# A change to a kernel

A Trainium2 kernel in Tile. Each change is traced through the code before it is run; then its result is given, and at the end why.

## The inputs

From the reference program:

~~~python
D_MODEL = 1024
BATCH = 1
SEQ = 256
DEPTH = 2
CHUNK = 64
Q_BLOCK = 128
MLA_HEADS = 8
MLA_NOPE = 64
MLA_ROPE = 32
MLA_V = 64
MLA_Q_RANK = 256
MLA_KV_RANK = 128
ROPE_THETA = 10000.0
CONV_GROUPS = 4
CONV_GROUP_WIDTH = 64
CONV_CH = CONV_GROUPS * CONV_GROUP_WIDTH
CONV_WIDTH = 3
SB_HEADS = 4
SB_HEAD_DIM = 64
SB_WIDTH = SB_HEADS * SB_HEAD_DIM
D_MIX = MLA_HEADS * MLA_V + CONV_CH + SB_WIDTH
IN_SIZES = (MLA_Q_RANK, MLA_KV_RANK, MLA_ROPE,
            CONV_CH, CONV_CH, CONV_CH,
            SB_WIDTH, SB_WIDTH, SB_WIDTH)
IN_COLS = sum(IN_SIZES)
IN_SPLITS = tuple(int(v) for v in np.cumsum(IN_SIZES)[:-1])
PEER_HEADS = 8
PEER_N_KEYS = 128
PEER_N_EXPERTS = PEER_N_KEYS * PEER_N_KEYS
PEER_D_KEY = 256
PEER_HALF = PEER_D_KEY // 2
PEER_TOPK = 16
PEER_TOKEN_BLOCK = 128
LN_EPS = 1e-5
RMS_EPS = 1e-6
DEEPNORM_ALPHA = (2.0 * DEPTH) ** 0.25
DEEPNORM_BETA = (8.0 * DEPTH) ** -0.25
NEG_INF = -1e30
GRID_W = 64
CTX_LEN = 256
HEAD_DIM = 64
N_Q_HEADS = 8
def setup_inputs(seed=0):
    out = dict(first_inputs(seed))
    for name, value in second_inputs(seed + 1).items():
        if name != "x":
            out[name + "_2"] = value
    return out
def setup_inputs(seed=0):
    import zlib
    import numpy as np
    out = dict(_drawn_inputs(seed))
    spreads = {}
    factors = {'q_norm_g': 8.0,
     'kv_norm_g': 8.0,
     'norm_pre_mix_2': 2.801,
     'norm_post_mix_2': 2.749,
     'norm_post_ffn_2': 2.94,
     'sink_2': 64.0}
    for name, (base, spread) in spreads.items():
        noise = np.random.default_rng([zlib.crc32(name.encode()), seed]).standard_normal(out[name].shape)
        drawn = base * np.exp(spread * noise) if base else spread * noise
        out[name] = __import__('jax').numpy.asarray(drawn.astype(out[name].dtype))
    for name, factor in factors.items():
        out[name] = (out[name] * factor).astype(out[name].dtype)
    return out
~~~

## The kernel

This version passes the check below. Parts that the changes do not touch are left out, as marked.

~~~python
import math
from contextlib import ExitStack, contextmanager
from functools import partial
import numpy as np
import concourse.bass as bass
import concourse.tile as tile
from concourse import mybir
from concourse._compat import with_exitstack
import concourse._compat as _compat
def _quiet(msg, *args, **kwargs):
    pass
_compat.warn_once_per_call_stack = _quiet
# ... lines 13 to 22 left out
OP = mybir.AluOpType
# ... lines 24 to 26 left out
S, D, L = 256, 1024, 2
KB = D // 128
# ... lines 29 to 42 left out
def _consts():
    p = np.arange(128)[:, None]
    c = np.arange(128)[None, :]
    cols = []
# ... lines 47 to 59 left out
    ph = np.full((128, 1), math.pi / 2)
# ... lines 61 to 71 left out
    return np.concatenate(cols, axis=1)
def _consts2():
    cols = []
# ... lines 75 to 80 left out
    for nm, m in (("CN", np.cos(ang) / 128.0), ("SN", -np.sin(ang) / 128.0)):
# ... lines 82 to 84 left out
    for nm, m in (("C64", np.cos(a64)), ("S64", np.sin(a64))):
# ... lines 86 to 112 left out
    return np.concatenate(cols, axis=1)
CONST1 = _consts()
CONST2 = _consts2()
def _layout(inp):
# ... lines 117 to 120 left out
    def cols(v, nb):
        return v.reshape(v.shape[:-1] + (nb, 128)).swapaxes(-1, -2)
# ... lines 123 to 142 left out
    small = [cols(g["q_norm_g"], 2), cols(g["kv_norm_g"], 1),
# ... lines 144 to 166 left out
def kernel_body(ctx: ExitStack, tc: tile.TileContext, a: dict, out: bass.AP, upto=99):
    nc = tc.nc
    V, SC, T, G, SP = nc.vector, nc.scalar, nc.tensor, nc.gpsimd, nc.sync
    const = ctx.enter_context(tc.tile_pool(name="const", bufs=1))
    small = ctx.enter_context(tc.tile_pool(name="small", bufs=2))
    ring = ctx.enter_context(tc.tile_pool(name="ring", bufs=3))
    dram = ctx.enter_context(tc.tile_pool(name="dram", bufs=1, space=DRAM))
    RAW, NHL = 5, 5
    def pool(name, side=None):
        return tc.tile_pool(name=name, bufs=1, side=side, reuse_waits="tile")
    PP = [None, {}]
    @contextmanager
    def banks(name, **tags):
        old = list(PP)
        with tc.tile_pool(name="ps_" + name, bufs=1, space=PSUM, reuse_waits="tile") as p:
            PP[:] = [p, tags]
            yield
        PP[:] = old
    def bank(shape, name, tag):
        return PP[0].tile(shape, F32, name=name, tag=tag, bufs=PP[1][tag])
# ... lines 187 to 193 left out
    def x_tile():
        return const.tile([128, 2, D], F32, name="x", tag="x8", bufs=1)
    X = [x_tile()]
    def flat(ap):
        return ap.rearrange("p a b -> p (a b)")
    def bcast_row(ap, n):
        return bass.AP(tensor=ap.tensor, offset=ap.offset, ap=[[0, 128], [1, n]])
    def raw_tile(src, shape):
        r = ring.tile([128] + shape, F32, name="raw", tag="raw", bufs=RAW)
        SP.dma_start(r, src)
        return r
    def split(dst_h, dst_l, src):
        SC.activation(dst_h, src, AF.Copy)
        return V.tensor_tensor(dst_l, src, dst_h, op=OP.subtract).ins
    LAST = [None]
    def wtile(src, shape, cuts=None):
        r = raw_tile(src, shape)
        parts = []
        c0 = 0
        for cut in cuts or [shape[0] // 2] * 2:
            sh = [cut] + shape[1:]
            h = ring.tile([128] + sh, F32R, name="wh", tag="wh", bufs=NHL)
            lo = ring.tile([128] + sh, F32R, name="wl", tag="wl", bufs=NHL)
            LAST[0] = split(h, lo, r[:, c0:c0 + cut])
            parts.append((h, lo))
            c0 += cut
        return parts
    def mm3(o, lh, ll, rh, rl, first, last):
        T.matmul(o, lh, rh, start=first, stop=False)
        T.matmul(o, lh, rl, start=False, stop=False)
        T.matmul(o, ll, rh, start=False, stop=last)
    def gemm_t(o, w, hh, hl, n0, n1):
        for k in range(KB):
            wh, wl = w[k // 4]
            mm3(o, wh[:, k % 4], wl[:, k % 4], hh[:, k, n0:n1], hl[:, k, n0:n1], k == 0, k == KB - 1)
    cT2 = const.tile([128, KB, 2, 16], F32, name="cT2")
    c8 = const.tile([128, 24], F32, name="c8")
    SP.dma_start(c8[:, 0:8], a["c1"])
    SP.dma_start(c8[:, 8:24], a["c2"])
    SC.activation(c8, c8, AF.Silu)
    for i in range(2):
        V.tensor_copy(cT2[:, :, i], c8[:, 8 + 8 * i:16 + 8 * i, None].to_broadcast([128, KB, 16]))
    def cvec(blk, k):
        if blk == 1:
            return c8[:, k:k + 1].to_broadcast([128, 32])
        return cT2[:, k]
# ... lines 240 to 250 stand in the diff
        ps = adabank.tile([128, 512], F32, name="adap", tag="ada")
# ... lines 252 to 258 stand in the diff
                T.matmul(ps[32 * q:32 * q + 32, :], cvec(blk, k), r[q // 2][:, 512 * (q % 2):512 * (q % 2) + 512],
                         start=k == 0, stop=k == KB - 1, skip_group_check=True, tile_position=(0, 32 * q))
            yield
        m = bias
        if add is None:
            V.tensor_tensor(m, ps, bias, op=OP.add)
        else:
            V.scalar_tensor_tensor(m, ps, cst(add), bias, op0=OP.add, op1=OP.add)
        ns = 1 if blk == 1 else 2
        rows = [h for h in range(2) if 2 * pair + h in (2, 5)]
        for s in range(ns):
            for h in rows:
                d = dram.tile([1, 1024], F32, name=f"mod{blk}{l}{pair}{s}")
                SP.dma_start(d.rearrange("a (b n) -> (a b) n", b=2), m[16 * s + 64 * h:64 * h + 64:32, :])
                mods[blk, l, 2 * pair + h, s] = d
        ps = adabank.tile([128, 4, 2, 2, 2, 16], F32, name="adat", tag="ada")
        for c in range(4):
            T.transpose(ps[:, c].rearrange("p a b s i -> p (a b s i)"), m[:, 128 * c:128 * c + 128], ident)
        for s in range(ns):
            for h in range(2):
                if h not in rows:
                    t = mcols[:, NC[0]:NC[0] + 8]
                    NC[0] += 8
                    V.tensor_copy(t.rearrange("p (b c) -> p c b", c=4), ps[:, :, h, :, s, 0])
                    mods[blk, l, 2 * pair + h, s] = t
    def mod_cols(blk, l, part, s=0):
        return mods[blk, l, part, s]
    def mod_row(dst, blk, l, part, s=0):
        SP.dma_start(dst, bcast_row(mods[blk, l, part, s], D))
    class Filler:
        def __init__(self, *gens, tied=False):
            self.gens = list(gens)
            self.debt = 0.0
            self.tied = tied
        def run(self, budget=1e9):
            self.debt += budget
            with tc.issue_after(LAST[0]) if self.tied else ExitStack():
                while self.gens and self.debt > 0:
                    try:
                        self.debt -= next(self.gens[0]) or 1.0
                    except StopIteration:
# ... lines 300 to 322 stand in the diff
        return o
# ... lines 324 to 335 stand in the diff
            if kind == "ln":
                SC.activation(xn[:, c], xt[:, c], AF.Identity, scale=r, bias=nb)
            else:
                V.tensor_scalar(xn[:, c], xt[:, c], r, None, op0=OP.mult)
            pt = bank([128, 4, 128], "hTp", tag)
# ... lines 341 to 343 left out
            for j in range(4):
                k = 4 * h + j
                if j % 2:
                    SC.activation(hf[:, k], pt[:, j], AF.Identity, scale=scc[:, k:k + 1], bias=shc[:, k:k + 1])
                else:
                    V.tensor_scalar(hf[:, k], pt[:, j], scc[:, k:k + 1], shc[:, k:k + 1], op0=OP.mult, op1=OP.add)
            k = slice(4 * h, 4 * h + 4)
            split(hh[:, k, t0:t0 + 128], hl[:, k, t0:t0 + 128], hf[:, k])
    Ttab = const.tile([128, S], F32, name="Ttab")
    Tnat = const.tile([128, 2, 64], F32, name="Tnat")
    def rope_tables():
        with pool("rope") as p:
            pi = p.tile([128, S], I32, name="pi")
            SP.dma_start(pi, bcast_row(a["pos"], S))
            an = p.tile([128, S], F32, name="an")
            V.tensor_copy(an, pi)
            V.tensor_scalar(an, an, cst("invf"), None, op0=OP.mult)
            kk = p.tile([128, S], F32, name="kk")
            V.tensor_scalar(kk, an, 1.0 / TWO_PI, MAGIC, op0=OP.mult, op1=OP.add)
            V.tensor_scalar(kk, kk, MAGIC, None, op0=OP.subtract)
            for c in (C1, C2, C3):
                V.scalar_tensor_tensor(an, kk, -c, an, op0=OP.mult, op1=OP.add)
            V.tensor_scalar(an, an, cst("phase"), None, op0=OP.add)
            V.tensor_scalar(kk, an, math.pi, -TWO_PI, op0=OP.is_gt, op1=OP.mult)
            V.tensor_tensor(an, an, kk, op=OP.add)
            V.tensor_scalar(an, an, math.pi, -math.pi, op0=OP.min, op1=OP.max)
            SC.activation(an, an, AF.Sin)
            V.tensor_scalar(Ttab, an, cst("sign"), None, op0=OP.mult)
            V.memset(Ttab[0:64], 1.0)
            pt = bank([128, 2, 128], "ropep", "m")
# ... lines 374 to 387 stand in the diff
            cw = p.tile([128, 9], F32, name="cw")
# ... lines 389 to 396 stand in the diff
            qln = p.tile([128, 2, 384], F32, name="qln")
            krn = p.tile([128, 2, 128], F32, name="krn")
            V.memset(krn, 0.0)
            proj = {n: p.tile([128, 2, S], F32, name="t" + n) for n in ("sq", "sk", "cb", "cc")}
            ph = sth.enter_context(pool(f"mixh{l}"))
            hh = ph.tile([128, KB, S], F32R, name="hh")
            hl = ph.tile([128, KB, S], F32R, name="hl")
            with pool(f"mixx{l}") as px:
                for tb in range(2):
                    make_hT(px, X[0][:, tb], "ln", sc, sh, hh, hl, 128 * tb, "m")
            pat = sth.enter_context(pool(f"mixa{l}"))
            pn = [[bank([128, 512], f"pn{tb}{c}", "m") for c in range(2)] for tb in range(2)]
            for k in range(KB):
                w = wtile(a["w1n"][l, 128 * k:128 * k + 128, :], [672], (416, 256))
                for tb in range(2):
                    t = slice(128 * tb, 128 * tb + 128)
                    for c, n in enumerate((416, 256)):
                        mm3(pn[tb][c][:, :n], hh[:, k, t], hl[:, k, t], w[c][0][:, :n], w[c][1][:, :n],
                            k == 0, k == KB - 1)
            for tb in range(2):
                pq, pv = pn[tb]
                junk = ph.tile([128, 256], F32, name="junk", bufs=2)
                ss = small.tile([128, 2], F32, name="ss2")
                SC.activation(junk, pq[:, 0:256], AF.Square, accum_out=ss[:, 0:1])
                SC.activation(junk[:, :128], pq[:, 256:384], AF.Square, accum_out=ss[:, 1:2])
                v = small.tile([128, 2], F32, name="ve2")
                V.tensor_scalar(v[:, 0:1], ss[:, 0:1], 1.0 / 256, RMS_EPS, op0=OP.mult, op1=OP.add)
                V.tensor_scalar(v[:, 1:2], ss[:, 1:2], 1.0 / 128, RMS_EPS, op0=OP.mult, op1=OP.add)
                ra = ph.tile([128, 2, 32], F32, name="ra", bufs=2)
# ... lines 426 to 430 left out
                r = power(v)
                V.tensor_scalar(qln[:, tb, 0:256], pq[:, 0:256], r[:, 0:1], None, op0=OP.mult)
                V.tensor_scalar(qln[:, tb, 256:384], pq[:, 256:384], r[:, 1:2], None, op0=OP.mult)
                SC.activation(sbv[:, tb], pv[:, 0:256], AF.Copy)
            order = ("cb", "cc", "ch", "sq", "sk")
            def turned(nm):
                i = 2 * order.index(nm)
# ... lines 438 to 444 stand in the diff
            turned("sq")
            turned("sk")
            wuq = pat.tile([128, 2, 8, 128], F32, name="wuq")
            SP.dma_start(wuq.rearrange("p a h c -> p (a h c)"), a["wuq"][l])
            wukv = pat.tile([128, 1024], F32, name="wukv")
            SP.dma_start(wukv, a["wukv"][l])
            lat = pat.tile([128, 3, S], F32, name="lat")
            kT = pat.tile([128, 8, S], F32, name="kT")
            pt = [bank([128, 2, S], f"latT{i}", "m") for i in range(2)]
# ... lines 454 to 460 left out
            SC.activation(kT[64:128, 0:4], krb, AF.Copy)
# ... lines 462 to 464 left out
            for hp in range(4):
# ... lines 466 to 469 left out
                SC.activation(kT[:64, 2 * hp:2 * hp + 2], ps[:64], AF.Copy)
                ps = bank([128, 2, S], "pq", "m")
# ... lines 472 to 476 left out
            for tb in range(2):
                ps = bank([128, 512], "pv", "m")
                T.matmul(ps, lat[:, 2, 128 * tb:128 * tb + 128], wukv[:, 512:1024], start=True, stop=True)
                SC.activation(vm[:, tb], ps, AF.Copy)
            PT = pat.tile([128, 8, 384], F32, name="PT")
            units = [(0, 0, 128), (0, 4, 128), (1, 0, 256), (1, 2, 256), (1, 4, 256), (1, 6, 256)]
            def soft(qb, hs, nk):
                nh = 512 // nk
# ... lines 485 to 491 stand in the diff
                V.tensor_scalar(mx[:, :nh], mx[:, :nh], -MLA_SCALE, None, op0=OP.mult)
                P = pat.tile([128, 512], F32, name="P", bufs=6).rearrange("p (h k) -> p h k", h=nh)
                sm = small.tile([128, 4], F32, name="sm", bufs=6)
                for j in range(nh):
                    SC.activation(P[:, j], ps[:, j], AF.Exp, scale=MLA_SCALE, bias=mx[:, j:j + 1], accum_out=sm[:, j:j + 1])
# ... lines 497 to 504 left out
            for h in range(4):
                pz = bank([128, 384], "pz", "m")
                r = slice(64 * (h % 2), 64 * (h % 2) + 64)
# ... lines 508 to 552 left out
            for s0 in (0, 128, 256):
                pa = bank([128, 4, 128], "pa", "m")
# ... lines 555 to 572 left out
            with banks(f"o{l}", pm=2), pool(f"mixo{l}") as p:
                rows = p.tile([128, 3, D], F32, name="rows1")
                mod_row(rows[:, 0], 1, l, 2)
                for i in range(2):
                    SP.dma_start(rows[:, 1 + i], bcast_row(a["rows1"][l, i], D))
                pm = [bank([128, 2, 512], f"pm{tb}", "pm") for tb in range(2)]
                korder = (4, 5, 0, 1, 2, 3, 6, 7)
                def out_mm(i, k, tb, w):
                    t = slice(128 * tb, 128 * tb + 128)
                    for n in range(2):
                        mm3(pm[tb][:, n], catH[:, k, t], catL[:, k, t], w[n][0], w[n][1], i == 0, i == KB - 1)
                kept = []
                for i, k in enumerate(korder):
                    w = p.tile([128, 2, 2, 512], F32R, name=f"wok{i}")
                    r = raw_tile(a["wo"][l, 128 * k:128 * k + 128, :], [1024])
                    for n in range(2):
                        split(w[:, n, 0], w[:, n, 1], r[:, 512 * n:512 * n + 512])
                    kept.append((i, k, [(w[:, n, 0], w[:, n, 1]) for n in range(2)]))
# ... lines 591 to 605 stand in the diff
            for tb in range(2):
                make_hT(p, X[0][:, tb], "ln", sc, sh, hh, hl, 128 * tb, "g")
            xd = dram.tile([2, 128, D], F32, name=f"xd{l}")
            for tb in range(2):
                SP.dma_start(xd[tb], X[0][:, tb])
            pk = p.tile([128, 16, 128], F32, name="pk")
            SP.dma_start(flat(pk), a["pk"][l])
# ... lines 613 to 615 left out
            def top16(v, ix, src):
                tmp = p.tile([128, 128], F32, name="ttmp", bufs=2)[:, :src.shape[-1]]
# ... lines 618 to 678 left out
            def top_first(b4, tb):
                for blk in range(4 * b4, 4 * b4 + 4):
                    top16(tk[tb]["v"][:, blk // 2, blk % 2], tk[tb]["ix"][:, blk // 2, blk % 2], s[tb][:, blk])
                    yield 1.0
            def scores(blk, q, pss):
                for tb in range(2):
                    T.matmul(pss[tb][:, blk % 4], q[:, 128 * tb:128 * tb + 128], pk[:, blk], start=True, stop=True)
            fl = Filler(tied=True)
            prev = None
            for b4 in range(4):
                pss = [bank([128, 4, 128], f"pss{tb}", "g") for tb in range(2)]
                for j in range(4):
                    blk = 4 * b4 + j
                    pq = bank([128, S], "pwq", "a")
                    gemm_t(pq, wtile(a["wq"][l, blk], [KB, 128]), hh, hl, 0, S)
                    q = p.tile([128, S], F32, name="pqT", bufs=3)
                    SC.activation(q, pq, AF.Copy)
                    if prev:
# ... lines 697 to 702 stand in the diff
                    SC.activation(s[tb][:, 4 * b4:4 * b4 + 4], pss[tb], AF.Copy)
                    fl.gens.append(top_first(b4, tb))
            gab = const.tile([128, 2, 4, S], F32, name="gab", tag="x8", bufs=1)
            def experts(j):
                ga = gab[:, j // 4 % 2]
                ps = bank([128, 2, S], "pact", "a")
                for c in range(2):
                    gemm_t(ps[:, c], wtile(a["U"][l, j + c], [KB, 128]), hh, hl, 0, S)
                SC.activation(ga[:, j % 4:j % 4 + 2], ps, AF.Gelu)
                if j % 4 == 2:
                    SC.dma_start(spill[:, j - 2:j + 2], ga)
            fl.gens += [stage2(0), stage2(1)]
            j = 0
            while fl.gens:
# ... lines 717 to 730 stand in the diff
                    for i in range(2):
                        c = t + i0 + i
                        if i:
                            V.tensor_scalar(AB[:, 1, i], iota, idxT[:, 1, c:c + 1], idxT[:, 2, c:c + 1], op0=OP.is_equal, op1=OP.mult)
                        else:
                            V.tensor_scalar(AB[:, 1, i], iota, idxT[:, 1, c:c + 1], None, op0=OP.is_equal)
# ... lines 737 to 743 stand in the diff
        while j < 128:
            experts(j)
            fl.run(0.7 * 128 / n)
            j += 2
# ... lines 748 to 796 stand in the diff
            k2 = p0.tile(list(CONST2.shape), F32, name="k2")
            SP.dma_start(k2, a["k2c"])
            xc = p0.tile([128, 2, D], F32, name="xc")
            for tb in range(2):
                SP.dma_start(xc[:, tb], a["ctx"][tb])
            def c2(n):
                return cst(n, k2)
            cosT, sinT = c2("cosT"), c2("sinT")
            sm2 = p0.tile([128, L, 16], F32, name="sm2")
            sink = p0.tile([128, L, 8], F32, name="sinkt")
            for l in range(L):
                SP.dma_start(sm2[:, l], a["small2"][l])
# ... lines 809 to 815 stand in the diff
        def cols(l, s, part, g0, nm):
            gs = p0.tile([128, KB], F32, name=f"{nm}gs{l}{s}")
            V.tensor_tensor(gs, mod_cols(2, l, part + 1, s), sm2[:, l, g0:g0 + 8], op=OP.mult)
            return gs, mod_cols(2, l, part, s)
        def proj_out(p, s, src, nkt, mh, ml, gpart, row, tags=("mix", "gpr", "jk"), keep=None, jkp=None):
            ssq = [small.tile([128, 2], F32, name=f"sq{tb}") for tb in range(2)]
            gpr = p.tile([128, 2, D], F32, name="gpr", tag=tags[1])
            gr, pr = gpr[:, 0], gpr[:, 1]
            SP.dma_start(pr, bcast_row(row, D))
            mod_row(gr, 2, l, gpart, s)
            V.tensor_tensor(gr, gr, pr, op=OP.mult)
            ps = [[bank([128, 512], "po", "m") for tb in range(2)] for n in range(2)]
            def mul(n, kt, tb, w):
                t = slice(128 * tb, 128 * tb + 128)
                for c in range(2):
                    k = 2 * kt + c
                    mm3(ps[n][tb], mh[:, k, t], ml[:, k, t], w[c][0][:, 0], w[c][1][:, 0], k == 0, k == 2 * nkt - 1)
# ... lines 833 to 835 left out
            def tail(tb):
                ss = small.tile([128, 1], F32, name="ss")
# ... lines 838 to 843 left out
            mixs = p.tile([128, 2, 2, 512], F32, name="mix", tag=tags[0])
            for n in range(2):
                ws = []
                for kt in range(nkt):
                    if keep and n:
                        w = keep.tile([128, 2, 2, 512], F32R, name=f"kw{kt}")
                        r = raw_tile(src[n, kt], [2, 512])
                        for c in range(2):
                            split(w[:, c, 0], w[:, c, 1], r[:, c])
                        ws.append([(w[:, c, 0:1], w[:, c, 1:2]) for c in range(2)])
                        continue
                    w = wtile(src[n, kt], [2, 512])
                    for tb in range(2):
                        mul(n, kt, tb, w)
                for tb in range(2):
                    for kt, w in enumerate(ws):
                        mul(n, kt, tb, w)
                    square(n, tb)
# ... lines 862 to 881 stand in the diff
        uT = pq.tile([128, 4, 512 if both else 256], F32, name="uT2")
        vn = pq.tile([128, 4, 128], F32, name="vn2")
        M12 = pq.tile([128, 4, 2, 128], F32, name="M12")
        with pool(f"pp{l}") as p:
            wf = p.tile([128, 256], F32, name="wf")
            SP.dma_start(wf, a["wf2"][l])
            V.memset(M12, 0.0)
            for i, nm in enumerate(("C64", "S64")):
                ps = bank([128, 4, 64], "pM", "m")
                T.matmul(ps, c2(nm), wf, start=True, stop=True)
                for h in range(2):
                    r = slice(64 * h, 64 * h + 64)
                    V.tensor_copy(M12[r, :, i, 64 * h:64 * h + 64], ps[r])
            def project(b, hs):
                w = wtile(a["w2t"][l, b], [KB, 128])
                for s, (hh, hl) in hs.items():
                    ps = bank([128, 256], "pw2", "m")
# ... lines 899 to 910 left out
            def finish(b, s, t, sb):
# ... lines 912 to 917 left out
                for kv in range(2) if b == 4 else (None,):
                    dst = qT[:, b, t] if kv is None else kT[:, kv, t]
                    src = sb
                    if kv is not None:
                        src = bank([128, 256], "pdup", "m")
                        T.matmul(src, c2(f"dup{kv}"), sb, start=True, stop=True)
                    if s == 1:
                        SC.activation(dst, src, AF.Copy)
                        continue
                    pr = bank([128, 256], "prot", "m")
                    T.matmul(pr, c2("rot" if kv is None else f"rotdup{kv}"), sb, start=True, stop=True)
                    r = p.tile([128, 256], F32, name="rt", bufs=3)
                    V.tensor_tensor(r, pr, sinT, op=OP.mult)
                    V.tensor_tensor(dst, src, cosT, op=OP.mult)
# ... lines 932 to 957 stand in the diff
                for qb in range(2):
                    nk = 512 if s == 0 else 256
                    k0 = 512 - nk
                    nkb = nk // 128
                    t0 = 256 * s + 128 * qb
                    po = bank([128, 4, 128], "po", "o")
                    for h2 in range(4):
                        kv = h2 // 2
                        ps = bank([128, 2, 512], "psc", "s")
                        for j in range(2):
                            r = slice(64 * j, 64 * j + 64)
                            T.matmul(ps[:, j, :nk], qT[r, h2, t0:t0 + 128], kT[r, kv, k0:512], start=True, stop=True)
                        if s == 0:
                            c = slice(128 - 128 * qb, 256 - 128 * qb)
                            V.tensor_tensor(ps[:, :, c], ps[:, :, c],
                                            c2(f"mask{qb}")[:, None, :].to_broadcast([128, 2, 128]), op=OP.add)
                        sk = sink[:, 2 * h2:2 * h2 + 2]
# ... lines 975 to 1002 left out
                    split(mh[:, 0:4, 128 * qb:128 * qb + 128], ml[:, 0:4, 128 * qb:128 * qb + 128], po)
                Y = p.tile([128, 2, 4, 2, 128], F32, name="Y")
                for nb in range(2):
                    py = bank([128, 4, 256], "py", "s")
# ... lines 1007 to 1010 left out
                for g2 in range(2):
                    pf = bank([128, 2, 256], "pf", "t")
                    for j in range(2):
                        for i, (nb, cs) in enumerate(((0, 0), (0, 1), (1, 0), (1, 1))):
                            m = c2(("CN", "SN")[cs])[:, 256 * nb:256 * nb + 256]
# ... lines 1016 to 1021 stand in the diff
        order = (1, 0) if both else (0,)
        H, act, fp = {}, {}, {}
        strt = ExitStack()
        stp = ExitStack()
        sto = ExitStack()
        def tops(s, hp):
            H[s] = [hp.tile([128, KB, S], F32R, name=f"f{i}{s}", tag=f"f{i}") for i in range(2)]
            cs = cols(l, s, 3, 8, "f")
            for tb in range(2):
                make_hT(fx, xs[s][:, tb], "rms", cs[0], cs[1], *H[s], 128 * tb, "m", 1)
        if both:
            fh = strt.enter_context(pool(f"ffh{l}", side="right"))
            fx = strt.enter_context(pool(f"ffx{l}", side="right"))
        po = sto.enter_context(pool(f"po{l}", side="right"))
        for s in order:
# ... lines 1037 to 1043 stand in the diff
        tops(order[0], fh)
        fa1 = stp.enter_context(pool(f"ffa{l}"))
        act[order[0]] = [fa1.tile([128, FB, S], F32R, name=f"a{i}") for i in range(2)]
        if both:
            fh0 = stp.enter_context(pool(f"ffg{l}"))
            sta = ExitStack()
            fa0 = sta.enter_context(pool(f"ffb{l}", side="right"))
            act[0] = [fa0.tile([128, FB, S], F32R, name=f"b{i}") for i in range(2)]
        for s in order:
            for f in range(FB):
                pg = bank([128, S], "pg", "m")
                gemm_t(pg, wtile(a["wg"][l, f], [KB, 128]), *H[s], 0, S)
                pu = bank([128, S], "pu", "m")
                gemm_t(pu, wtile(a["wu"][l, f], [KB, 128]), *H[s], 0, S)
                sg = fx.tile([128, S], F32, name="sg", bufs=2)
                SC.activation(sg, pg, AF.Silu)
                V.tensor_tensor(sg, sg, pu, op=OP.mult)
                split(act[s][0][:, f], act[s][1][:, f], sg)
                if s and f == FB - 6:
                    tops(0, fh0)
        nxt = None
        for s in order[::-1]:
            proj_out(fh, s, a["wd"][l], FB // 2, *act[s], 5, a["rows2"][l, 1], ("f0", "f1", "xn"), jkp=fx)
            if both and s == 0:
                sta.close()
# ... lines 1069 to 1100 stand in the diff
    for n, v in arrays.items():
        a[n] = nc.dram_tensor(f"in_{n}_dram", v.shape, mybir.dt.from_np(v.dtype), kind="ExternalInput").ap()
    out = nc.dram_tensor("out_0_dram", (1, S, D), F32, kind="ExternalOutput").ap()
    with tile.TileContext(nc) as tc:
        kernel_body(tc, a, out, upto)
def kernel(**inputs):
    import concourse.bacc as bacc
    from concourse.bass_utils import run_bass_kernel_spmd
# ... lines 1109 to 1113 left out
~~~

## The check

Each version is built for the chip and then run in the instruction-level simulator with its race detector on. The run must end, and the outputs must be finite and agree with the reference within bounds. A version can fail by a data race, a semaphore race, a deadlock, NaN or inf, wrong values, a read of memory that it has not written, or a refusal by the build. The simulator fills memory that was never written with NaN and refuses most reads of bytes that still belong to an earlier tile. Tile gives a tile its slot at its first write; tiles of one tag take their slots in the order in which the code first writes them, while other ready work may be reordered; a deadlock over slots is found when the kernel is built.

## Change 1, to the kernel above

~~~diff
--- before.py
+++ after.py
@@ -240,11 +240,11 @@
     mods = {}
     mcols = const.tile([128, 192], F32, name="mcols")
     NC = [0]
-    def ada(blk, l, pair, rp=None):
+    def ada(blk, l, pair, rp, bufs=4):
         w, b = (a["ada1"], a["adab1"]) if blk == 1 else (a["ada2"], a["adab2"])
         n0 = 2048 * pair
         add = [["addhi", "addhi"], ["addlo", None], ["addall", "addlo"]][pair][blk - 1]
-        bias = ring.tile([128, 512], F32, name="abias", bufs=1)
+        bias = rp.tile([128, 512], F32, name="abias", bufs=1)
         for q in range(4):
             row = b[l, n0 + 512 * q:n0 + 512 * (q + 1)]
             SP.dma_start(bias[32 * q:32 * q + 32], bass.AP(tensor=row.tensor, offset=row.offset, ap=[[0, 32], [1, 512]]))
@@ -252,7 +252,7 @@
         for k in range(KB):
             r = []
             for h in range(2):
-                t = (rp or ring).tile([128, 1024], F32, name="adaw" if rp else "raw", bufs=4 if rp else RAW)
+                t = rp.tile([128, 1024], F32, name="adaw", bufs=bufs)
                 SP.dma_start(t, w[l, 128 * k:128 * k + 128, n0 + 1024 * h:n0 + 1024 * h + 1024])
                 r.append(t)
             for q in range(4):
@@ -300,23 +300,23 @@
                         self.gens.pop(0)
             if not self.gens:
                 self.debt = 0.0
-    def power(var):
-        r = small.tile(list(var.shape), F32, name="rstd", tag=f"rstd{var.shape[-1]}")
+    def power(var, u=""):
+        r = small.tile(list(var.shape), F32, name="rstd", tag=f"rstd{var.shape[-1]}{u}")
         G.tensor_tensor(r, var, cst("half").to_broadcast(list(var.shape)), op=OP.pow)
         return r
-    def ln_stats(xt):
-        st = small.tile([128, 2, 6], F32, name="st")
+    def ln_stats(xt, u=""):
+        st = small.tile([128, 2, 6], F32, name="st" + u)
         for h in range(2):
             V.bn_stats(st[:, h], xt[:, 512 * h:512 * h + 512])
-        mv = small.tile([128, 2], F32, name="mv")
+        mv = small.tile([128, 2], F32, name="mv" + u)
         V.bn_aggr(mv, st)
-        v = small.tile([128, 1], F32, name="ve")
+        v = small.tile([128, 1], F32, name="ve" + u)
         V.tensor_scalar(v, mv[:, 1:2], LN_EPS, None, op0=OP.add)
-        return mv[:, 0:1], power(v)
-    def rms_from(ss, n):
-        v = small.tile([128, 1], F32, name="ve")
+        return mv[:, 0:1], power(v, u)
+    def rms_from(ss, n, u=""):
+        v = small.tile([128, 1], F32, name="ve" + u)
         V.tensor_scalar(v, ss, 1.0 / n, RMS_EPS, op0=OP.mult, op1=OP.add)
-        return power(v)
+        return power(v, u)
     def neg_mul(m, r):
         o = small.tile([128, 1], F32, name="nm")
         V.scalar_tensor_tensor(o, m, -1.0, r, op0=OP.mult, op1=OP.mult)
@@ -324,12 +324,12 @@
     def make_hT(work, xt, kind, scc, shc, hh, hl, t0, tag, bufs=2):
         xn = work.tile([128, D], F32, name="xn", tag="xn", bufs=bufs)
         if kind == "ln":
-            m, r = ln_stats(xt)
+            m, r = ln_stats(xt, "h")
             nb = neg_mul(m, r)
         else:
-            ss = small.tile([128, 1], F32, name="ss")
+            ss = small.tile([128, 1], F32, name="ssh")
             SC.activation(xn, xt, AF.Square, accum_out=ss)
-            r = rms_from(ss, D)
+            r = rms_from(ss, D, "h")
         hf = work.tile([128, KB, 128], F32, name="hf", bufs=bufs)
         for h in range(2):
             c = slice(512 * h, 512 * h + 512)
@@ -374,14 +374,33 @@
             for tb in range(2):
                 T.transpose(pt[:, tb], Ttab[:, 128 * tb:128 * tb + 128], ident)
             V.tensor_copy(Tnat, pt[:, :, 64:128])
-    def resid_ln(w, tb, ps, gate, lg, lb):
-        t = w.tile([128, D], F32, name="rl", bufs=2)
+    def resid_ln(w, tb, ps, gate, lg, lb, t=None):
+        if t is None:
+            t = w.tile([128, D], F32, name="rl", bufs=2)
         V.tensor_tensor(t, flat(ps), gate, op=OP.mult)
         V.scalar_tensor_tensor(t, X[0][:, tb], ALPHA, t, op0=OP.mult, op1=OP.add)
         m, r = ln_stats(t)
         V.scalar_tensor_tensor(t, t, m, lg, op0=OP.subtract, op1=OP.mult)
         V.scalar_tensor_tensor(X[0][:, tb], t, r, lb, op0=OP.mult, op1=OP.add)
+    AHEAD = []
     def mixer(l):
+        sta = ExitStack()
+        ap = sta.enter_context(pool(f"ada{l}"))
+        if l == 0:
+            for tb in range(2):
+                SP.dma_start(X[0][:, tb], a["x"][tb])
+            with banks("first", m=1):
+                rope_tables()
+            Filler(ada(1, 0, 0, ap)).run()
+            ex = Filler(ada(1, 0, 1, ap), ada(1, 0, 2, ap))
+        else:
+            AHEAD[:] = [sta, None]
+            yield
+            yield
+            ex = Filler(ada(1, 1, 1, ap), ada(1, 1, 2, ap))
+            ex.run(9.0)
+            yield
+        pace = len(ex.gens) / 2.0
         stp = ExitStack()
         stp.enter_context(banks(f"m{l}", m=7))
         with pool(f"mix{l}") as p:
@@ -389,8 +408,6 @@
             SP.dma_start(cw, a["small1"][l])
             sh, sc = mod_cols(1, l, 0), mod_cols(1, l, 1)
             sth = ExitStack()
-            adar = sth.enter_context(pool(f"adar{l}", side="right"))
-            ex = Filler(ada(1, l, 1, adar), ada(1, l, 2, adar))
             catH = p.tile([128, KB, S], F32R, name="catH")
             catL = p.tile([128, KB, S], F32R, name="catL")
             sbv = p.tile([128, 2, 256], F32, name="sbv")
@@ -438,7 +455,7 @@
                 ps = bank([128, 2, S], nm, "m")
                 for j in range(2):
                     gemm_t(ps[:, j], wtile(a["w1t"][l, i + j], [KB, 128]), hh, hl, 0, S)
-                    ex.run(1.0)
+                    ex.run(pace)
                 if nm in proj:
                     SC.activation(proj[nm], ps, AF.Copy)
                 return ps
@@ -485,7 +502,7 @@
                 ps = bank([128, nh, nk], "ps", "m")
                 for j in range(nh):
                     T.matmul(ps[:, j], qT[:, hs + j, 128 * qb:128 * qb + 128], kT[:, hs + j, 0:nk], start=True, stop=True)
-                ex.run(1.0)
+                ex.run(pace)
                 V.memset(ps[0:64, :, nk - 64:nk], NEG)
                 mx = small.tile([128, 4], F32, name="mx")
                 V.tensor_reduce(mx[:, :nh], ps, axis=AX.X, op=OP.max)
@@ -591,15 +608,22 @@
                 for tb in range(2):
                     for i, k, w in kept:
                         out_mm(i, k, tb, w)
+                ex = Filler(ada(1, 1, 0, ap) if l == 0 else ada(2, 0, 0, ap))
+                ex.run(8.0)
                 for tb in range(2):
                     resid_ln(p, tb, pm[tb], rows[:, 0], rows[:, 1], rows[:, 2])
-    def peer(l, extra):
+        AHEAD[:] = [sta, ex]
+    def peer(l, nxt):
+        sta, ex = AHEAD
         st = ExitStack()
         st.enter_context(banks(f"pa{l}", a=4, g=3))
-        pa = st.enter_context(pool(f"peer{l}"))
-        hh = pa.tile([128, KB, S], F32R, name="hh")
-        hl = pa.tile([128, KB, S], F32R, name="hl")
-        idxT = pa.tile([128, 3, S], F32, name="idxT")
+        stpa = ExitStack()
+        pa = stpa.enter_context(pool(f"peer{l}", side="right"))
+        hh = pa.tile([128, KB, S], F32R, name="hh", tag="ha")
+        hl = pa.tile([128, KB, S], F32R, name="hl", tag="hb")
+        NAB = 2
+        side = pa.tile([128, 768 + 512 * NAB], F32, name="side", tag="c")
+        idxT = side[:, 0:768].rearrange("p (a s) -> p a s", a=3)
         spill = dram.tile([128, 128, S], F32, name=f"spill{l}")
         with pool(f"topk{l}") as p:
             sh, sc = mod_cols(1, l, 3), mod_cols(1, l, 4)
@@ -697,6 +721,8 @@
                         scores(*prev)
                     prev = (blk, q, pss)
                     fl.run(1.8)
+                    if blk == 3:
+                        ex.run()
                 scores(*prev)
                 prev = None
                 for tb in range(2):
@@ -717,14 +743,16 @@
                 experts(j)
                 fl.run(2.5)
                 j += 2
-        stg = ExitStack()
-        gp = stg.enter_context(pool(f"gates{l}", side="right"))
-        Gt = gp.tile([128, S, 128], F32, name="Gt")
+        sta.close()
+        stg = [ExitStack(), ExitStack()]
+        Gt = [stg[i].enter_context(pool(f"gates{l}{i}", side=[None, "right"][i])).tile([128, S, 64], F32, name=f"Gt{i}")
+              for i in range(2)]
         def gates():
             for t in range(0, S, 4):
                 ps = bank([128, 4, 128], "pG", "g")
                 for i0 in (0, 2):
-                    AB = pa.tile([128, 2, 2, 128], F32, name="AB", bufs=2)
+                    n = 768 + 512 * ((t + i0) // 2 % NAB)
+                    AB = side[:, n:n + 512].rearrange("p (a b c) -> p a b c", a=2, b=2)
                     u = slice(t + i0, t + i0 + 2)
                     V.tensor_tensor(AB[:, 0], iota[:, None, :].to_broadcast([128, 2, 128]),
                                     idxT[:, 0, u, None].to_broadcast([128, 2, 128]), op=OP.is_equal)
@@ -737,7 +765,8 @@
                             SC.activation(AB[:, 1, i], AB[:, 1, i], AF.Copy, scale=idxT[:, 2, c:c + 1])
                         T.matmul(ps[:, i0 + i], AB[:, 0, i], AB[:, 1, i], start=True, stop=True)
                     if i0:
-                        SC.activation(Gt[:, t:t + 4], ps, AF.Copy)
+                        SC.activation(Gt[0][:, t:t + 4], ps[:, :, 0:64], AF.Copy)
+                        V.tensor_copy(Gt[1][:, t:t + 4], ps[:, :, 64:128])
                     yield 0.7
         fl.gens.append(gates())
         n = (128 - j) // 2
@@ -748,49 +777,52 @@
         fl.run()
         st.close()
         stb = ExitStack()
-        stb.enter_context(banks(f"pb{l}", acc=2))
-        with pool(f"peerb{l}") as p:
-            acc = [bank([128, 2, 512], f"acc{tb}", "acc") for tb in range(2)]
-            rows = p.tile([128, 1, D], F32, name="rows2")
-            ahead = []
-            last = None
-            def spilled(j):
-                W = p.tile([128, 2, S], F32, name="W", bufs=4)
-                SP.dma_start(W, spill[:, j:j + 2])
-                ahead.append(W)
-            for j in (0, 2, 4):
-                spilled(j)
-            for j in range(0, 128, 2):
-                W = ahead.pop(0)
-                if j + 6 < 128:
-                    spilled(j + 6)
-                with tc.issue_after(last) if last else ExitStack():
-                    V.tensor_tensor(W, W, Gt[:, :, j:j + 2].rearrange("p t j -> p j t"), op=OP.mult)
-                WH = p.tile([128, 2, S], F32R, name="WH", bufs=2)
-                WL = p.tile([128, 2, S], F32R, name="WL", bufs=2)
-                last = split(WH, WL, W)
-                v = []
-                for c in range(2):
-                    v.append(wtile(a["V"][l, :, j + c, :], [1024]))
-                for c, tb in ((0, 0), (0, 1), (1, 0), (1, 1)) if j < 126 else ((0, 0), (1, 0), (0, 1), (1, 1)):
-                    t = slice(128 * tb, 128 * tb + 128)
-                    for n in range(2):
-                        mm3(acc[tb][:, n], WH[:, c, t], WL[:, c, t], *v[c][n], j + c == 0, j + c == 127)
-                if j % 12 == 0:
-                    extra.run(1.0)
-                if j == 100:
-                    extra.run()
-                    mod_row(rows[:, 0], 1, l, 5)
-                    X[0] = x_tile()
-                    for tb in range(2):
-                        SP.dma_start(X[0][:, tb], xd[tb])
-            stg.close()
-            with pool(f"peerc{l}", side="right") as pr:
-                gb = pr.tile([128, 2, D], F32, name="gb2")
-                for i in range(2):
-                    SP.dma_start(gb[:, i], bcast_row(a["rows1"][l, 2 + i], D))
+        stb.enter_context(banks(f"pb{l}", acc=2, m=3))
+        acc = [bank([128, 2, 512], f"acc{tb}", "acc") for tb in range(2)]
+        Ws = pa.tile([128, 4, 2, S], F32, name="Ws", tag="ha")
+        WHL = pa.tile([128, 2, 2, 2, S], F32R, name="WHL", tag="hb")
+        stl = ExitStack()
+        last = None
+        def spilled(j):
+            SP.dma_start(Ws[:, j // 2 % 4], spill[:, j:j + 2])
+        for j in (0, 2, 4):
+            spilled(j)
+        for j in range(0, 128, 2):
+            W = Ws[:, j // 2 % 4]
+            if j + 6 < 128:
+                spilled(j + 6)
+            with tc.issue_after(last) if last else ExitStack():
+                V.tensor_tensor(W, W, Gt[j // 64][:, :, j % 64:j % 64 + 2].rearrange("p t j -> p j t"), op=OP.mult)
+            WH, WL = WHL[:, j // 2 % 2, 0], WHL[:, j // 2 % 2, 1]
+            last = split(WH, WL, W)
+            v = []
+            for c in range(2):
+                v.append(wtile(a["V"][l, :, j + c, :], [1024]))
+            for c, tb in ((0, 0), (0, 1), (1, 0), (1, 1)) if j < 126 else ((0, 0), (1, 0), (0, 1), (1, 1)):
+                t = slice(128 * tb, 128 * tb + 128)
+                for n in range(2):
+                    mm3(acc[tb][:, n], WH[:, c, t], WL[:, c, t], *v[c][n], j + c == 0, j + c == 127)
+            if j == 62:
+                stg[0].close()
+                next(nxt)
+                lb = stl.enter_context(pool(f"lb{l}")).tile([128, D], F32, name="lb")
+            if j == 70:
+                rows = pa.tile([128, 2, D], F32, name="rows2", tag="c")
+                mod_row(rows[:, 0], 1, l, 5)
+                for i, r in enumerate((rows[:, 1], lb)):
+                    SP.dma_start(r, bcast_row(a["rows1"][l, 2 + i], D))
+                X[0] = x_tile()
                 for tb in range(2):
-                    resid_ln(pr, tb, acc[tb], rows[:, 0], gb[:, 0], gb[:, 1])
+                    SP.dma_start(X[0][:, tb], xd[tb])
+            if j == 100:
+                next(nxt)
+        stg[1].close()
+        rl = pa.tile([128, 2, D], F32, name="rl2", tag="ha")
+        for tb in range(2):
+            resid_ln(None, tb, acc[tb], rows[:, 0], rows[:, 1], lb, rl[:, tb])
+        stl.close()
+        next(nxt)
+        stpa.close()
         stb.close()
     def second():
         with pool("b2") as p0:
@@ -809,7 +841,7 @@
                 SP.dma_start(sink[:, l], bcast_row(a["sink"][l], 8))
             pre = None
             for l in range(L):
-                pre = second_layer(l, p0, xc, c2, cosT, sinT, sm2, sink[:, l], pre)
+                pre = yield from second_layer(l, p0, xc, c2, cosT, sinT, sm2, sink[:, l], pre)
     def second_layer(l, p0, xc, c2, cosT, sinT, sm2, sink, pre):
         both = l == 0
         xs = (X[0], xc)
@@ -862,20 +894,27 @@
                     if n:
                         tail(tb)
         def turn_in(p, s, cs, nm, bufs, px=None):
-            hh = p.tile([128, KB, S], F32R, name=f"{nm}h{s}")
-            hl = p.tile([128, KB, S], F32R, name=f"{nm}l{s}")
+            hh, hl = [p.tile([128, KB, S], F32R, name=f"{nm}{i}{s}", tag=f"{nm}{i}") for i in range(2)]
             for tb in range(2):
                 make_hT(px or p, xs[s][:, tb], "rms", cs[0], cs[1], hh, hl, 128 * tb, "m", bufs)
             return hh, hl
+        if both:
+            stc = ExitStack()
+            pc = stc.enter_context(pool("ctx"))
+            yield
+            h1 = turn_in(pc, 1, cols(l, 1, 0, 0, "a"), "a", 2)
+            yield
         stm = ExitStack()
         stq = ExitStack()
-        stq.enter_context(banks(f"q{l}", m=7))
+        if not both:
+            stq.enter_context(banks(f"q{l}", m=7))
         pm = stm.enter_context(pool(f"m{l}", side="left" if both else "right"))
         mixT = {}
-        for s in (1, 0) if both else (0,):
-            mixT[s] = [pm.tile([128, KB, S], F32R, name=f"mix{s}{i}") for i in range(2)]
+        def mix_tiles(s):
+            mixT[s] = [pm.tile([128, KB, S], F32R, name=f"mix{s}{i}", tag=f"mix{s}{i}") for i in range(2)]
+        if both:
+            mix_tiles(1)
         stu = ExitStack()
-        pl = stu.enter_context(pool(f"l{l}"))
         pq = stu.enter_context(pool(f"q{l}"))
         qT = pq.tile([128, 4, 512 if both else 256], F32, name="qT2")
         kT = pq.tile([128, 2, 512], F32, name="kT2")
@@ -932,26 +971,30 @@
                     V.tensor_tensor(dst, dst, r, op=OP.add)
             later = []
             if both:
-                h1 = turn_in(p, 1, cols(l, 1, 0, 0, "a"), "a", 2)
                 for b in (4, 5, 0, 1, 2, 3, 6, 7, 8, 9):
                     project(b, {1: h1})
-                h0 = turn_in(p, 0, cols(l, 0, 0, 0, "a"), "a", 2)
+                yield
+                stq.enter_context(banks(f"q{l}", m=7))
+                h0 = turn_in(pm, 0, cols(l, 0, 0, 0, "a"), "mix0", 2, pc)
                 for b in (4, 5, 0, 1, 2, 3, 6, 7, 8, 9):
                     project(b, {0: h0})
             else:
                 h0, sth0 = pre
                 for b in (0, 1, 2, 3, 6, 7, 8, 9):
                     project(b, {0: h0})
-                h1 = turn_in(pl, 1, cols(l, 1, 0, 0, "a"), "a", 2, p)
+                h1 = turn_in(pm, 1, cols(l, 1, 0, 0, "a"), "mix0", 2, p)
                 for b in (4, 5):
                     project(b, {0: h0, 1: h1})
             while later:
                 later.pop()()
+            mix_tiles(0)
         stq.close()
+        sta = ExitStack()
+        ap = sta.enter_context(pool(f"adb{l}", side="right"))
         if both:
-            ex = Filler(ada(2, 0, 1), ada(2, 0, 2), ada(2, 1, 0))
+            ex = Filler(ada(2, 0, 1, ap), ada(2, 0, 2, ap), ada(2, 1, 0, ap))
         else:
-            ex = Filler(ada(2, 1, 1), ada(2, 1, 2))
+            ex = Filler(ada(2, 1, 1, ap), ada(2, 1, 2, ap))
         with pool(f"at2{l}") as p, banks(f"at{l}", s=2, t=2, o=1):
             for s in (1, 0) if both else (0,):
                 mh, ml = mixT[s]
@@ -1016,6 +1059,7 @@
                             T.matmul(pf[:, j], Y[:, nb, 2 * g2 + j, cs], m, start=i == 0, stop=i == 3)
                     split(mh[:, 4 + 2 * g2:6 + 2 * g2], ml[:, 4 + 2 * g2:6 + 2 * g2], pf)
             ex.run()
+        sta.close()
         stu.close()
         stf = ExitStack()
         stf.enter_context(banks(f"f{l}", m=7))
@@ -1037,7 +1081,9 @@
             proj_out(po, s, a["wo2"][l], 4, *mixT[s], 2, a["rows2"][l, 0], keep=None if both else po)
         sto.close()
         stm.close()
-        if not both:
+        if both:
+            stc.close()
+        else:
             sth0.close()
             fh = strt.enter_context(pool(f"ffh{l}", side="right"))
             fx = strt.enter_context(pool(f"ffx{l}", side="right"))
@@ -1069,32 +1115,31 @@
                 sth = ExitStack()
                 sth.callback(strt.close)
                 ph = sth.enter_context(pool("first1", side="right"))
-                nxt = turn_in(ph, 0, cols(1, 0, 0, 0, "a"), "a", 1), sth
+                nxt = turn_in(ph, 0, cols(1, 0, 0, 0, "a"), "a", 1, fx), sth
         stp.close()
         if not both:
             strt.close()
         stf.close()
         return nxt
-    with banks("first", m=1):
-        with pool("adar", side="right") as rp:
-            Filler(ada(1, 0, 0, rp)).run()
-        for tb in range(2):
-            SP.dma_start(X[0][:, tb], a["x"][tb])
-        rope_tables()
     done = 0
     def finish():
         for tb in range(2):
             SP.dma_start(out[0, 128 * tb:128 * tb + 128, :], X[0][:, tb])
+    gens = [mixer(0), mixer(1), second()]
     for l in range(L):
-        mixer(l)
+        for _ in gens[l]:
+            pass
         done += 1
         if done >= upto:
+            AHEAD[0].close()
             return finish()
-        peer(l, Filler(ada(1, 1, 0) if l == 0 else ada(2, 0, 0)))
+        peer(l, gens[l + 1])
         done += 1
         if done >= upto:
+            AHEAD[0].close()
             return finish()
-    second()
+    for _ in gens[2]:
+        pass
     finish()
 def build(nc, arrays, upto=99):
     a = {}
~~~

### Trace

1. The diff, in order.
 - `ada`: bias and weights come from `rp`, the weights with tag `adaw` and `bufs` of 4; `ring` loses `abias`.
 - `power`, `ln_stats`, `rms_from` and `make_hT`: a tag suffix, "h" inside `make_hT`.
 - `resid_ln`: optional target `t`.
 - `mixer`: becomes a generator, with pool `ada{l}`, `AHEAD` and `pace`.
 - `peer`: `pa` moves to the right with tags ha, hb and c, `side` holds idxT and AB, and `Gt` is halved.
 - `peer` second half: `Ws` and `WHL` by index, banks acc=2 and m=3, and `next(nxt)` at j=62, at j=100 and after the loop.
 - `second` and `second_layer`: become generators, with pool `ctx`, shared tags mix0, and pool `adb`.
 - Bottom: `gens`, and drained loops.

2. `ada` and `ex`. For l=0, `ada(1,0,0)` runs to its end, and pairs 1 and 2 are paced by `pace` = 1.0. At the end of mixer(0), `ada(1,1,0)` gets a budget of 8.0, and `ex.run()` after blk==3 finishes it. For l=1, `ex.run(9.0)` takes eight yields of pair 1, then StopIteration, then one yield of pair 2, so one generator is left and `pace` = 0.5. `ada(2,0,0)` ends in peer(1) at blk 3, before `cols(l, 1, 0, 0, "a")` at j=100 reads `mods[2,0,...]`. Every mod has a writer before its read.

3. PSUM. `pb{l}` holds acc, two tiles of [128,2,512] F32 = 2 banks each, so 4, plus m=3, making 7. `adabank` already existed beside 7-bank groups. That is 8 of 8 at 2 KiB. `PP` points to `pb` when the generator resumes, so "m" exists there. Closed.

4. Tags in `pa`. ha: `hh` is 8·256·4 = 8192 B, `Ws` 4·2·256·4 = 8192 B, `rl2` 2·1024·4 = 8192 B. hb: `hl` is 8192 B and `WHL` 2·2·2·256·4 = 8192 B. c: `side` is (768+1024)·4 = 7168 B and `rows2` 8192 B, and the slot takes the larger. `hh` is last read by `experts(126)`, before `Ws` is first written. `side` is last read in gates, before j=70. `Ws` is last read at j=126, before `rl2`. The order of first writes agrees with the last reads.

5. `side` as AB. n = 768 + 512·((t+i0)//2 % 2): t=0, i0=0 gives 768; i0=2 gives 1280; t=4 gives 768 again; the last, t=252, i0=2, is 127%2 = 1, so 1280..1792, inside the tile. The slices are one tile, so the tracked accesses order reuse two steps later. The two `Gt` copies read one bank from ScalarE and VectorE. The Trainium skill's PSUM page calls simultaneous reads a collision; the tracker serializes a same-bank pair within a tensor. Both are legal on their engines.

6. `Gt` halves. Columns 0:64 go to Gt[0] and 64:128 to Gt[1]. j=0 reads Gt[0][..., 0:2], j=62 reads Gt[0][..., 62:64], j=64 reads Gt[1][..., 0:2], j=126 reads Gt[1][..., 62:64]. `stg[0].close()` at j=62 stands after the multiply. `Ws` slots: j=0→0, 2→1, 4→2, and at j=0 `spilled(6)`→3; at j=2 `spilled(8)`→0, whose earlier reader is the split of j=0, tracked. At j=120 `spilled(126)` is the last. Sound.

7. Pool stacks. Left: ada0, mix closed, topk closed, then `sta.close()`, gates l0, closed at j=62, then whatever `next(nxt)` opens, then lb. Right: pa, then gates l1. At the end gates l1 closes, then lb, then the third `next`, then pa. Each close takes the top of its side.

8. What does each `next(nxt)` run? In peer(0), `nxt` is mixer(1): the first opens `ada1` and yields, the second does nothing, the third runs ada. After that mixer(1) reads `X[0]` through the list, by then the new tile. Good.

9. In peer(1), `nxt` is `second()`. At j==62 its body starts: pool b2, the loads, then `second_layer(0, ...)`, whose first lines are `both = l == 0` and `xs = (X[0], xc)`. Only then come pool `ctx` and the first `yield`. So `xs[0]` is bound at j=62. The line `X[0] = x_tile()` stands under `if j == 70:`, four trips later. Which tile does `xs[0]` hold?

10. At j=62 of peer(1), `X[0]` is the tile made at j=70 of peer(0). In peer(1) it was stored to `xd`, and then `gab = const.tile(..., tag="x8", bufs=1)` took the same one-slot tag; the third user is the new X at j=70. `xs[0]` is thus the first of three tiles on one slot. Is `xs` bound again later? The printed lines after each yield use it without assigning: `turn_in(pm, 0, cols(l, 0, 0, 0, "a"), "mix0", 2, pc)` calls `make_hT(px or p, xs[s][:, tb], ...)` with s=0. In the old code `second()` was called after peer(1), so `X[0]` was already the third tile; that order is what the move removed.

11. What happens on a read of the first tile? Tile makes one release per tile, which depends on all of its accessors, and a later tile of that tag gets its slot at its first write once the slot is released. Accessors of the old X now include `make_hT` for s=0, traced after peer(1). Then `gab`, first written by `SC.activation(ga[:, j % 4:j % 4 + 2], ps, AF.Gelu)`, must wait for that read.

12. Can that read run before `gab`? It writes `xn` in pool `ctx`, which opens where gates l0 was released, and `xn` is also used earlier for s=1. Gt[0]'s last reader is the multiply at j=62, which takes `W` from `spill`, which is stored from `ga`. So: gab's slot ← release of old X ← read in turn_in ← `ctx` space ← Gt[0] released ← `spill` ← gab. The cycle holds on every schedule, and a slot deadlock is found at the build.

13. Remaining places. `mix0` tags: h0 in `pm` is released before `mix_tiles(0)` is written, since that call follows the projections. For l=1 `turn_in(pm, 1, ...)` works the same way. Part of the body of the `later` closures is left out. `stc.close()` follows `stm.close()`, the left top. The suffix tags only separate statistics.

14. Weighing. The index, tag and bank changes close. The binding of `xs` before `X[0]` is replaced does not: it reads a tile whose single slot two later tiles must take. If the build let the stale handle through, the read would meet a superseded tile, a later and lesser alternative. The slot cycle is met first, so the forecast is a deadlock.

Verdict before the run: it deadlocks (chance of passing: 5 in 100).

### Result

The version deadlocked.

~~~text
DeadlockException: Deadlock detected!
Tile gab_13634 (needed by I-13704, InstActivation from kernel.py::737) is waiting for a slot of tag 'x8' of pool 'const' (bufs=1); all of that tag's slots are held by x_10000.
Tile pact_13977 (needed by I-13988, InstMatmult from kernel.py::222) is waiting for a slot of tag 'a' of pool 'ps_pa1' (bufs=4); all of that tag's slots are held by pact_13635, pact_13723, pact_13806, pact_13894.
Tile wh_14073 (needed by I-14075, InstActivation from kernel.py::206) is waiting for a slot of tag 'wh' (without tag= or offset=, a tile's tag is its name) of pool 'ring' (bufs=5); all of that tag's slots are held by wh_13980, wh_13984, wh_14014, wh_14018, wh_14069.
Tile raw_14267 (needed by I-14268, InstDMACopy from kernel.py::203) is waiting for a slot of tag 'raw' (without tag= or offset=, a tile's tag is its name) of pool 'ring' (bufs=5); all of that tag's slots are held by raw_14067, raw_14101, raw_14153, raw_14187, raw_14233.
If the tiles on a line above must be live at the same time, raise bufs= for their tag or give some of them another tag.
  line 1156, in kernel: build(nc, arrays)
  line 1149, in build: with tile.TileContext(nc) as tc:
~~~

## Trying a fix

Steps 9 to 12 found this fault. The message's x_10000 is the old X that `xs[0]` still names, and gab_13634 is the next user of the one slot of x8. The pact, wh and raw lines are the queue behind it. The repair here binds `xs` anew before the s=0 read.

~~~diff
--- before.py
+++ after.py
@@ -976,4 +976,5 @@
                 yield
                 stq.enter_context(banks(f"q{l}", m=7))
+                xs = (X[0], xc)
                 h0 = turn_in(pm, 0, cols(l, 0, 0, 0, "a"), "mix0", 2, pc)
                 for b in (4, 5, 0, 1, 2, 3, 6, 7, 8, 9):
~~~

The rebinding runs after peer(1) has ended, so `xs[0]` is the tile made at j=70, and the closures read the new value. The earlier parts touch only `xs[1]`. The old X keeps no reader after `gab`, so the cycle is cut. No tile, bank or byte is added. What remains is a second fault behind the first, in SBUF space, in the early projections or in left-out lines. That risk is moderate, so a pass is likely. Chance of passing: 80 in 100.

The patched version passed the check.

The run confirms that the late reads through the old `xs[0]` held the slot, and it shows no second fault; the patched version was not run on a chip. The patch cures the fault: those reads now name the live tile, and no early start or overlap is given up. Binding `xs` only once the first `yield` inside `if both:` has resumed, at j == 100, would likely serve as well; that was not run.

## Why change 1 failed

A tile's slot is released only after all its accessors, and a tuple such as `xs` keeps the tile that it was built with, whatever `X[0]` names later. The first follows from how Tile makes releases, the second from Python. In the original kernel the same line was safe because `second()` was called after peer(1), when `X[0]` already named the new tile.

On a chip. The build stops while the instructions are being ordered, so no program exists and nothing reaches a chip.

The trace in hindsight. No step was contradicted by the runs. Steps 9 to 12 decided it: the early binding, the one-slot tag and the cycle back to `gab`. The first result settles the doubt of step 14, deadlock or superseded tile. In step 12 the link through the space of `ctx` is inferred from pool order; the message shows only the slots that are held. Step 13 leaves part of the `later` closures to left-out lines.

To carry over. When a call becomes a generator that is started earlier, check each handle that it binds before a `yield` and uses after it, such as `xs = (X[0], xc)`, against the place where that handle is replaced, and check whether a later tile needs the slot that the old handle keeps.
